# A change to a kernel

A Trainium2 kernel in Tile. Each change is traced through the code before it is run; then its result is given, and at the end why.

## The inputs

From the reference program:

~~~python
D_MODEL = 1024
BATCH = 1
SEQ = 512
DEPTH = 1
MEM_LEN = 256
EPS = 1e-6
BRANCH_WIDTH = 512
N_BRANCH = 3
A_WIDTH = BRANCH_WIDTH
A_HEADS = 8
A_HEAD_DIM = A_WIDTH // A_HEADS
A_CONV = 4
RG_C = 8.0
B_HEADS = 4
B_DK = BRANCH_WIDTH // B_HEADS
B_DV = BRANCH_WIDTH // B_HEADS
B_CONV = 4
B_CHUNK = 64
C_WIDTH = BRANCH_WIDTH
C_GROUP = 16
C_GROUPS = C_WIDTH // C_GROUP
C_STATE = 64
X_HEADS = 4
X_HEAD_DIM = D_MODEL // X_HEADS
D_FF = 3 * D_MODEL
FFN_CONV = 3
IN_SPLITS = (A_WIDTH, A_WIDTH,
             B_HEADS * B_DK, B_HEADS * B_DK,
             B_HEADS * B_DV, B_HEADS * B_DV,
             B_HEADS, B_HEADS,
             C_WIDTH,
             N_BRANCH * D_MODEL)
D_IN = sum(IN_SPLITS)
kernel_name = "hybrid_rglru_deltanet_s5_block"
~~~

The reference program's inputs, by name, type and shape:

~~~text
x: float32 [1, 512, 1024]
mem: float32 [1, 256, 1024]
mix_norm: float32 [1, 1024]
w_in: float32 [1, 1024, 6664]
b_gate: float32 [1, 3072]
a_conv_w: float32 [1, 4, 512]
a_conv_b: float32 [1, 512]
a_w_r: float32 [1, 8, 64, 64]
a_b_r: float32 [1, 512]
a_w_i: float32 [1, 8, 64, 64]
a_b_i: float32 [1, 512]
a_lam: float32 [1, 512]
b_conv_w: float32 [1, 4, 1536]
b_a_log: float32 [1, 4]
b_dt_bias: float32 [1, 4]
b_norm: float32 [1, 128]
c_lam_re: float32 [1, 32, 64]
c_lam_im: float32 [1, 32, 64]
c_log_dt: float32 [1, 32]
c_b_re: float32 [1, 32, 64, 16]
c_b_im: float32 [1, 32, 64, 16]
c_c_re: float32 [1, 32, 16, 64]
c_c_im: float32 [1, 32, 16, 64]
c_d: float32 [1, 512]
c_glu_w: float32 [1, 512, 512]
c_glu_b: float32 [1, 512]
w_branch: float32 [1, 3, 512, 1024]
w_out: float32 [1, 1024, 1024]
xa_norm: float32 [1, 1024]
mem_norm: float32 [1, 1024]
xa_w_q: float32 [1, 1024, 1024]
xa_w_kv: float32 [1, 1024, 2048]
xa_w_o: float32 [1, 1024, 1024]
ffn_norm: float32 [1, 1024]
ffn_w_up: float32 [1, 1024, 6144]
ffn_conv_w: float32 [1, 3, 6144]
ffn_conv_b: float32 [1, 6144]
ffn_w_down: float32 [1, 3072, 1024]
final_norm: float32 [1024]
~~~

## The kernel

This version passes the check below. Parts that the changes do not touch are left out, as marked.

~~~python
from contextlib import ExitStack
import numpy as np
import concourse.bass as bass
import concourse.tile as tile
from concourse import mybir
F32 = mybir.dt.float32
F32R = mybir.dt.float32r
AF = mybir.ActivationFunctionType
ALU = mybir.AluOpType
AX = mybir.AxisListType
EPS = 1e-6
GA_N = (2, 2, 0)
CH = 1.14
LV = 0.91
XW = 30.0
VW = 10.0
GW = 20.0
SPD = 30.0
NW = 20.0
MY = 8.0
RW = 9.69
IY = 1.6
VY = 2.41
RY = 2.6
M0 = 2.86
HY = 2.79
HRW = 4.0
TY = 2.4
NS, NP, WB = 18, 2, 3
WARM = 6
XA, GA, Q_, K_, V_, Z_ = 0, 4, 8, 12, 16, 20
# ... lines 32 to 64 left out
ORDER = weight_order()
class Layout:
    def __init__(self, items):
        self.off = {}
        n = 0
        for name, w in items:
            self.off[name] = (n, w)
            n += w
        self.n = n
PAR = Layout([
# ... lines 75 to 80 left out
CST = Layout([("ident", 128), ("ones", 128), ("triu", 128), ("pm", 128), ("nm", 128),
              ("q32", 64)])
class Kern:
    def __init__(self, ctx, tc, ap):
        self.tc, self.nc, self.ap = tc, tc.nc, ap
        self.sd = tc.nc.sync
        p = lambda name, bufs=1, **k: ctx.enter_context(tc.tile_pool(name=name, bufs=bufs, **k))
        self.cpool = p("const")
# ... lines 89 to 91 left out
        self.slots = p("slots", NS)
        self.tmp = p("tmp", 10)
        self.small = p("small", 2)
        self.ps = p("psm", 4, space=bass.MemoryType.PSUM)
# ... lines 96 to 102 left out
    def slot(self, name, dt=F32):
        return self.slots.tile([128, 2048], dt, tag="slot", name=name)
    def t512(self, name, dt=F32):
        return self.tmp.tile([128, 512], dt, tag="t", name=name)
    def psm(self, name):
        return self.ps.tile([128, 512], F32, tag="m", name=name)
    def psd(self, name):
        return self.pd.tile([128, 512], F32, tag="d", name=name)
    def par(self, name):
        o, w = PAR.off[name]
        return self.P[:, o:o + w]
    def cst(self, name):
        o, w = CST.off[name]
        return self.C[:, o:o + w]
    def act(self, out, in_, func=AF.Copy, **k):
        return self.nc.scalar.activation(out=out, in_=in_, func=func, **k)
    def tt(self, out, a, b, op, eng=None):
        return (eng or self.nc.vector).tensor_tensor(out=out, in0=a, in1=b, op=op)
    def ts(self, out, a, s1, s2=None, op0=ALU.mult, op1=None, eng=None):
        e = eng or self.nc.vector
        if op1 is None:
            return e.tensor_scalar(out=out, in0=a, scalar1=s1, scalar2=None, op0=op0)
        return e.tensor_scalar(out=out, in0=a, scalar1=s1, scalar2=s2, op0=op0, op1=op1)
    def stt(self, out, a, s, b, op0, op1):
        return self.nc.vector.scalar_tensor_tensor(out=out, in0=a, scalar=s, in1=b, op0=op0, op1=op1)
    def mm(self, out, lhsT, rhs, start, stop):
        return self.nc.tensor.matmul(out, lhsT=lhsT, rhs=rhs, start=start, stop=stop)
    def tr(self, out, in_):
        return self.nc.tensor.transpose(out, in_, self.cst("ident"))
    def start(self, g):
        e = [g, 0.0]
        self.gens.append(e)
        return e
    def pump(self, us):
        for e in list(self.gens):
            e[1] -= us
            while e[1] <= 0:
                try:
                    e[1] += next(e[0]) or 2.6
                except StopIteration:
                    self.gens.remove(e)
                    break
    def drain(self, e):
        while e in self.gens:
            self.pump(1.3)
    def mms(self, ps, ws, xs, first=True, last=True, pump=True):
        nk = len(ws)
        us = 0.216 * ps.shape[-1] / 512
# ... lines 151 to 160 left out
    def mms3(self, ps, w, e, x, first, last):
        p = self.passes([z[:, e * 128:(e + 1) * 128] for z in w], x)
        for q, (l, r) in enumerate(p):
            self.mm(ps, l, r, first and q == 0, last and q == 2)
    def w_dma(self, upto):
        while self.dma_i < min(upto, len(ORDER)):
            i = self.dma_i
            t = self.raw.tile([128, 1024], F32, tag="raw", name=f"raw{i}")
            self.nc.sync.dma_start(out=t, in_=self.ap["wts"][i])
            self.rawt[i] = t
            self.dma_i += 1
    def w_split(self, upto):
        while self.split_i < min(upto, len(ORDER)):
            i = self.split_i
            self.w_dma(i + 1)
            r = self.rawt.pop(i)
            h = self.whi.tile([128, 1024], F32R, tag="hi", name=f"whi{i}")
            l = self.wlo.tile([128, 1024], F32R, tag="lo", name=f"wlo{i}")
            self.act(h, r)
            self.tt(l, r, h, ALU.subtract)
            self.wt[i] = (h, l)
            self.split_i += 1
    def wnext(self, key, ahead=WB - 1):
        i = self.wi
        assert ORDER[i] == key, (ORDER[i], key)
        self.wi += 1
        self.w_split(i + 1 + ahead)
        self.w_dma(self.split_i + 1)
        return self.wt.pop(i)
    @staticmethod
    def passes(w, x):
        (wh, wl), (xh, xl) = w, x
        return [(wh, xh), (wh, xl), (wl, xh)]
    def group(self, keys, xs, n=512, late=1, pump=True, kouter=False):
        nk = len(xs)
        out = []
        ws = [self.wnext(k, ahead=max(0, WB - len(keys))) for k in keys] if len(keys) > 1 else None
# ... lines 198 to 206 left out
        return pss
    def split(self, hi, lo, src, scale=1.0):
        if isinstance(scale, float) and scale == 1.0:
            ins = self.act(hi, src)
            self.tt(lo, src, hi, ALU.subtract)
        else:
            ins = self.act(hi, src, scale=scale)
            self.stt(lo, src, scale, hi, ALU.mult, ALU.subtract)
        return ins
    def kx(self, name):
        t = [self.slot(f"{name}{i}") for i in range(2)]
        self.xs = t
        return [t[k // 4][:, (k % 4) * 512:(k % 4 + 1) * 512] for k in range(8)]
    def kslots(self, name, nk=8, n=512, dt=F32R):
        per = 2048 // n
        hs = [self.slot(f"{name}h{i}", dt) for i in range((nk + per - 1) // per)]
        ls = [self.slot(f"{name}l{i}", dt) for i in range((nk + per - 1) // per)]
        v = lambda s, k: s[k // per][:, (k % per) * n:(k % per + 1) * n]
        return [(v(hs, k), v(ls, k)) for k in range(nk)]
    def sumsq(self, acc, k, x, nk, n=512, apart=0, eng=None):
        s = acc if k == 0 else self.t512("sq")[:, :n]
        self.act(s, x, AF.Square)
        if k > 0 and k < nk - apart:
            self.tt(acc, acc, s, ALU.add, eng)
        return s
    def rstd(self, parts, n=512, bc=True, name="r", copy=True, pin=False):
        nt = n // 128
        ps = self.psd("ssp")
# ... lines 235 to 238 left out
        rt = self.small.tile([128, 4], F32, tag="rt", name="rt")
# ... lines 240 to 246 left out
    def bcast_rows(self, rt, name, copy=True):
# ... lines 248 to 252 left out
        ps = self.psd("rbp")
# ... lines 254 to 256 left out
        rb = self.small.tile([128, 512], F32, tag="rb", name="rb", bufs=1)
        self.act(rb[:, :nt * 128], ps[:, :nt * 128])
        return rb
    def run(self):
        nc = self.nc
        cp = self.cpool
        self.P = cp.tile([128, PAR.n], F32, name="par")
        self.C = cp.tile([128, CST.n], F32, name="cst")
        x = self.kx("x")
        self.eps = cp.tile([128, 1], F32, name="eps")
        xin = self.ap["xT"]
        w01 = [self.raw.tile([128, 1024], F32, tag="raw", name=f"raw{i}") for i in range(2)]
        for k in range(8):
# ... lines 270 to 272 left out
            if k % 2 == 0:
                for i in range(2):
                    c = slice(k * 128, k * 128 + 256)
                    nc.sync.dma_start(out=w01[i][:, c], in_=self.ap["wts"][i, :, c])
        self.dma_i = 2
        nc.sync.dma_start(out=self.C, in_=self.ap["cst"])
        z = self.t512("z")
        nc.vector.memset(z, 0.0)
        ps = self.psd("warm")
        for i in range(WARM):
            self.mm(ps[:, :256], z[:, :128], z[:, :256], True, True)
        nc.vector.memset(self.eps, EPS)
        self.pads = []
        for i in range(NP):
            t = cp.tile([128, 515], F32, name=f"pad{i}")
            nc.vector.memset(t[:, 0:3], 0.0)
            self.pads.append(t)
        self.padi = 0
        par5 = self.s5_params()
# ... lines 292 to 294 left out
        hl = [(self.whi.tile([128, 1024], F32R, tag="hi", name=f"whi{i}"),
               self.wlo.tile([128, 1024], F32R, tag="lo", name=f"wlo{i}")) for i in range(2)]
        for k in range(8):
            self.split(*xg[k], x[k], self.par("g_mix")[:, k:k + 1])
            if k % 2 == 0:
                c = slice(k * 128, k * 128 + 256)
                for i in range(2):
                    self.split(hl[i][0][:, c], hl[i][1][:, c], w01[i][:, c])
        self.wt = {0: hl[0], 1: hl[1]}
        self.split_i = 2
        for k in range(8):
            self.sumsq(acc, k, x[k], 8)
        pss = self.group([("uc", 0), ("uc", 1)], xg, kouter=True, pump=False)
        pss += self.group([("uc", 2)], xg, pump=False)
        rt, rb = self.rstd([acc])
        self.mixer(x, xg, rb, pss, par5)
    def conv(self, ps, taps, nt, bias, out, rb=None):
        t = self.pads[self.padi % NP]
        self.padi += 1
        if rb is None:
            self.act(t[:, 3:], ps)
        else:
            self.tt(t[:, 3:], ps, rb, ALU.mult)
        if bias is None:
            self.act(out, t[:, 3:], AF.Copy, scale=taps[:, nt - 1:nt])
        else:
            self.act(out, t[:, 3:], AF.Identity, scale=taps[:, nt - 1:nt], bias=bias)
        for j in range(nt - 1):
            o = 3 - (nt - 1) + j
            self.stt(out, t[:, o:o + 512], taps[:, j:j + 1], out, ALU.mult, ALU.add)
    def mixer(self, x, xg, rb, pss, par5):
        nc = self.nc
        cp = self.cpool
        bcw = self.par("b_cw")
        self.sub_done = self.dgates_done = self.s5_done = self.br0_done = self.z_done = False
        self.mg = None
        self.uperm = self.slot("uperm")
        def s5_delta():
            yield from par5
            yield from self.s5()
            self.s5_done = True
        self.start(s5_delta())
        for i in range(4):
            ps = pss[i] if i < 3 else self.group([("uc", i)], xg)[0]
            nrj = lambda a: a.rearrange("p (n r j) -> p n r j", r=2, j=4)
            self.tt(self.uperm[:, i * 512:(i + 1) * 512].rearrange("p (j r n) -> p n r j", r=2, j=4), nrj(ps), nrj(rb), ALU.mult)
        h = self.kslots("h")
        for k in range(8):
            tk = self.t512("ht")
            self.stt(tk, x[k], self.par("g_mix")[:, k:k + 1], rb, ALU.mult, ALU.mult)
            self.split(*h[k], tk)
        self.kraw, self.qraw, self.vraw = self.slot("kraw"), self.slot("qraw"), self.slot("vraw")
        def qkv_evac(ps, t, rb=None):
            dst, h = {K_: self.kraw, Q_: self.qraw, V_: self.vraw}[t // 4 * 4], t % 4
            a = self.t512("cv")
            w = t - Q_
            self.conv(ps, bcw[:, w * 4:w * 4 + 4], 4, None, a, rb)
            self.act(dst[:, h * 512:(h + 1) * 512], a, AF.Silu)
        for t in list(range(K_, K_ + 4)) + list(range(Q_, Q_ + 4)) + list(range(V_, V_ + 4)):
            early = K_ <= t < K_ + 3
            ps = self.group([("in", t)], xg if early else h)[0]
            qkv_evac(ps, t, rb if early else None)
            if t == K_ + 3:
                self.wg = [cp.tile([128, 256], F32, name=f"wg{i}") for i in range(2)]
                for i in range(2):
                    self.wg_dma(i)
            if t == Q_:
# ... lines 362 to 365 left out
                for k in range(8):
                    for q in range(2):
                        self.mm(pb[:16], w3[:, k, :16], h[k][q], k == 0 and q == 0, k == 7 and q == 1)
                    self.pump(0.43)
                bt = self.t512("bt")[0:16]
# ... lines 371 to 374 left out
                self.ba = cp.tile([128, 4, 8], F32, name="ba")
# ... lines 376 to 383 left out
        for i in range(4):
# ... lines 385 to 390 left out
            self.act(ga, ps, AF.Gelu_apprx_tanh)
            rgs.append(self.start(self.rglru(i, xf, ga)))
            if i == 1:
                self.z = self.slot("z")
# ... lines 395 to 398 left out
        hbg = cp.tile([128, 24], F32, name="hbg")
# ... lines 400 to 403 left out
        def gates(br, mp):
            tg = []
            for j in range(2):
                m = 2 * mp + j
                ps = self.group([("gate", br * 8 + m)], h)[0]
                u = tga[:, m * 512:(m + 1) * 512] if br == 0 and m < 4 else self.t512("gu")
                self.act(u, ps, AF.Tanh, scale=0.5, bias=hbg[:, br * 8 + m:br * 8 + m + 1])
                tg.append(u)
            return tg
        for br in (0, 2, 1):
            tgs = [gates(br, mp) for mp in range(GA_N[br])] if br != 1 else []
            if br == 0:
                for g in rgs:
                    self.drain(g)
                y = self.ya
            elif br == 2:
# ... lines 420 to 424 left out
                y = self.yc
            else:
                while self.mg is None:
                    self.pump(1.3)
# ... lines 429 to 434 left out
            for mp in range(4):
                tg = tgs[mp] if mp < len(tgs) else gates(br, mp)
                w = self.wnext(("br", br, mp))
                for j in range(2):
# ... lines 439 to 441 left out
                    if br == 0:
                        self.stt(mv(m), tg[j], 1.0, ps, ALU.add, ALU.mult)
                    else:
                        t = self.t512("pr")
                        self.stt(t, tg[j], 1.0, ps, ALU.add, ALU.mult)
                        self.stt(mv(m), t, 0.5 if br == 2 else 1.0, mv(m), ALU.mult, ALU.add)
                    if br == 1:
                        self.split(*msp[m], mv(m))
        self.x = self.kx("x1")
        self.residual("out", msp, 0.5, "g_xa", first=True)
        self.attention()
    def residual(self, key, xs, scale, gname, first=False):
        acc = self.t512("acc2")
        xg = None
        groups = [[0, 1]] + [[m] for m in range(2, 8)]
        for g in groups:
            pss = self.group([(key, m) for m in g], xs, pump=False)
            for m, ps in zip(g, pss):
                if first:
                    x0 = self.t512("x0")
                    self.nc.sync.dma_start(out=x0, in_=self.ap["xT"][:, m])
                else:
                    x0 = self.x[m]
                self.stt(self.x[m], ps, scale, x0, ALU.mult, ALU.add)
                if xg is None:
                    xg = self.kslots("xg")
# ... lines 468 to 470 left out
    def delta(self):
        nc = self.nc
        sm = lambda name, w, dt=F32: self.cpool.tile([128, w], dt, name=name)
# ... lines 474 to 476 left out
        vtok = self.vraw
        ss = sm("ss", 32)
        for ti, (src, dst) in enumerate(((self.kraw, None), (self.qraw, None), (self.vraw, vtok))):
            for h in range(4):
                ps = self.psd("trp")
# ... lines 482 to 484 left out
                if ti < 2:
                    jk = self.t512("junk")
                    for n in range(4):
                        c = slice(n * 128, (n + 1) * 128)
                        self.act(jk[:, c], ps[:, c], AF.Square,
                                 accum_out=ss[:, ti * 16 + h * 4 + n:ti * 16 + h * 4 + n + 1])
                if ti == 2:
                    self.act(hv(dst, h), ps)
        rk, rq, nrk, br, nbr = (sm(n, 16) for n in ("rk", "rq", "nrk", "bvr", "nbr"))
        self.act(ss, ss, AF.Sqrt, bias=self.eps)
        nc.vector.reciprocal(out=ss, in_=ss)
        rk = ss[:, 0:16]
        self.ts(rq, ss[:, 16:32], 128 ** -0.5)
        self.ts(nrk, rk, -1.0)
        while not self.dgates_done:
            yield
# ... lines 501 to 512 left out
        for h in range(4):
# ... lines 514 to 516 left out
            R = E = hv(Rs, h)
            D, DT = self.t512("D"), self.t512("DT")
# ... lines 519 to 523 left out
            self.act(E, R, AF.Exp)
            self.act(D, D, AF.Exp, scale=-1.0)
            self.act(DT, DT, AF.Exp)
            pk, pq = self.psd("pk"), self.psd("pq")
            for n in range(4):
                c = slice(n * 128, (n + 1) * 128)
                self.mm(pk[:, c], un(self.kraw, h, n), un(self.kraw, h, n), True, True)
                self.mm(pq[:, c], un(self.kraw, h, n), un(self.qraw, h, n), True, True)
            yield 0.5
            for n in range(4):
                c = slice(n * 128, (n + 1) * 128)
                self.stt(un(nA, h, n), pk[:, c], nbr[:, h * 4 + n:h * 4 + n + 1], D[:, c], ALU.mult, ALU.mult)
            self.tt(hv(qk, h), pq, DT, ALU.mult)
            self.act(hv(ktok, h), pt)
# ... lines 538 to 542 left out
        dA = self.dr.tile([16, 4, 32, 32], F32, name="dA")
        dX = self.dr.tile([2, 16, 4, 32, 16], F32, name="dX")
# ... lines 545 to 554 left out
        yield NW
        nc.vector.memset(nB[:, 0::33], 1.0)
        for h in range(4):
            self.tt(u4(hv(ktok, h)), u4(hv(ktok, h)), kd[:, h * 4:h * 4 + 4].unsqueeze(2).to_broadcast([128, 4, 128]), ALU.mult)
        b3 = nB.rearrange("p (i j) -> p i j", i=32)
        x3 = X32.rearrange("p (i j) -> p i j", i=32)
        for i in range(1, 32):
            nj, nc_ = (i, i) if i < 16 else (i + 1, 16)
            o = tm[:, :nj * nc_].rearrange("p (c j) -> p c j", c=nc_)
            self.tt(o, b3[:, i, :nj].unsqueeze(1).to_broadcast([128, nc_, nj]),
                    x3[:, :nj, :nc_].rearrange("p j c -> p c j"), ALU.mult)
            nc.vector.tensor_reduce(out=x3[:, i, :nc_], in_=o, axis=AX.X, op=ALU.add)
            if i % 3 == 0 or i > 16:
                yield IY
# ... lines 569 to 571 left out
        X = self.slot("X")
        self.gz(X, 0.0)
        xv = X.rearrange("p (u c) -> p u c", u=16)
        for b in range(4):
            for s in range(2):
                c = 32 * b + 16 * s
                nc.gpsimd.dma_start(out=xv[32 * b:32 * b + 32, :, c:c + 16], in_=dX[s, :, b].rearrange("u i j -> i u j"))
        Z = self.Zi = self.slot("Zi")
        self.sub_done = True
        yield XW
        for h in range(4):
            nc.vector.transpose(hv(Z, h), hv(X, h))
        msk = self.cst("q32")
        u8 = lambda t: t.rearrange("p (u c) -> p u c", u=8)
        sec = lambda t: t.rearrange("p (k s c) -> p k s c", s=2, c=32)[:, :, 1, :]
        Qt = []
        for gi in range(2):
# ... lines 589 to 594 left out
            Q = self.t512("Qt")
            self.tt(u8(Q[:96]), u8(ps[:96]), msk[:96].unsqueeze(1).to_broadcast([96, 8, 64]), ALU.mult)
            Qt.append(Q)
        for gi in range(2):
            ps = self.psd("Zp")
# ... lines 600 to 604 left out
            self.tt(zs, zs, ps[:96].rearrange("p (u k c) -> p u k c", u=8, c=32), ALU.add)
        lo, up = slice(0, 64), slice(64, 128)
        lo8 = lambda t, g: t[lo, g * 1024:(g + 1) * 1024].rearrange("p (u c) -> p u c", u=8)
        for gi in range(2):
# ... lines 609 to 614 left out
        for gi in range(2):
# ... lines 616 to 620 left out
            Q = self.t512("Qt")
            self.act(Q[lo], ps[lo])
            Qt.append(Q)
        for gi in range(2):
            ps = self.psd("Zp")
# ... lines 626 to 635 left out
        S = None
        vt = lambda n: vtok.rearrange("p (h n c) -> p h n c", h=4, n=4)[:, :, n, :]
        for n in range(4):
            r = self.t512("r")
            r3 = r.rearrange("p (h c) -> p h c", h=4)
            if S is not None:
# ... lines 642 to 645 left out
                for h in range(4):
                    self.stt(r3[:, h], pm[:, h * 128:(h + 1) * 128], nrk[:, h * 4 + n:h * 4 + n + 1], vt(n)[:, h], ALU.mult, ALU.add)
            else:
                nc.vector.tensor_copy(r3, vt(n))
            pv = self.psd("vn")
            for h in range(4):
# ... lines 652 to 655 left out
            if n < 3:
                pS = self.psd("Sp")
                for h in range(4):
                    c = slice(h * 128, (h + 1) * 128)
                    self.mm(pS[:, c], un(kdec, h, n), vn[:, c], True, True)
            po = self.psd("op")
            for h in range(4):
                c = slice(h * 128, (h + 1) * 128)
                if S is not None:
                    self.mm(po[:, c], un(qeT, h, n), S[:, c], True, False)
                self.mm(po[:, c], un(qk, h, n), vn[:, c], S is None, True)
            yield CH
            if n < 3:
                Sn = self.t512("S")
                for h in range(4):
                    c = slice(h * 128, (h + 1) * 128)
                    if S is None:
                        nc.vector.tensor_copy(Sn[:, c], pS[:, c])
                    else:
                        self.stt(Sn[:, c], S[:, c], gt[:, h * 4 + n:h * 4 + n + 1], pS[:, c], ALU.mult, ALU.add)
                S = Sn
            self.act(ov(n), po.rearrange("p (h c) -> p h c", h=4))
            jk = self.t512("junk")
            for h in range(4):
                self.act(jk[:, h * 128:(h + 1) * 128], un(qeT, h, n), AF.Square,
                         accum_out=oss[:, n * 4 + h:n * 4 + h + 1])
        rqn = rq.rearrange("p (h n) -> p n h", h=4)
        o3 = oss.rearrange("p (n h) -> p n h", n=4)
        self.tt(o3, o3, rqn, ALU.mult)
        self.tt(o3, o3, rqn, ALU.mult)
        self.act(oss, oss, AF.Sqrt, scale=1.0 / 128, bias=self.eps)
        nc.vector.reciprocal(out=oss, in_=oss)
        self.tt(o3, o3, rqn, ALU.mult)
        yield 6
# ... lines 690 to 692 left out
        for n in range(4):
# ... lines 694 to 698 left out
            yield
            self.stt(full.rearrange("p (h n c) -> p h n c", h=4, n=4)[:, :, n, :],
                     ps.rearrange("p (h c) -> p h c", h=4), self.par("b_norm"), z3[:, :, n, :], ALU.mult, ALU.mult)
        for h in range(4):
            self.split(*yb[h], hv(full, h))
        self.yb = yb
    def gt(self, out, a, b, op):
        return self.pin(self.nc.gpsimd.tensor_tensor(out=out, in0=a, in1=b, op=op))
    def gs(self, out, a, s1, s2=None, op0=ALU.mult, op1=None):
        return self.pin(self.ts(out, a, s1, s2, op0, op1, eng=self.nc.gpsimd))
    def gz(self, out, v=0.0):
        return self.pin(self.nc.gpsimd.memset(out, v))
    def pin(self, ins):
        self.tc.keep_in_program_order(ins)
        return ins
    def exp(self, out, x, k, r, e):
        M = 12582912.0
# ... lines 716 to 731 left out
    def delta_gates(self):
        sm = lambda name, w: self.cpool.tile([128, w], F32, name=name)
# ... lines 734 to 736 left out
        bv = lambda t: t.rearrange("p (h n) -> p h n", h=4)
        self.act(bv(beta), ba[:, :, 0:4].rearrange("p c h -> p h c"), AF.Tanh, scale=0.5)
        self.gs(xs[:, 16:20], self.par("a_lam"), -1.0)
        self.gs(t[:, 20:24], self.par("b_alog"), 1.0)
        self.gs(beta, beta, 0.5, 0.5, ALU.mult, ALU.add)
        self.gt(bv(xs[:, :16]), ba[:, :, 4:8].rearrange("p c h -> p h c"),
                self.par("b_dtb").unsqueeze(2).to_broadcast([128, 4, 4]), ALU.add)
        x, w = xs[:, :20], slice(0, 20)
        self.gs(t[:, w], x, 0.0, -2.0, ALU.max, ALU.mult)
        self.gt(t[:, w], t[:, w], x, ALU.add)
# ... lines 747 to 749 left out
        yield SPD
        self.pin(self.nc.vector.reciprocal(out=s, in_=s))
        self.gt(s, s, t[:, w], ALU.mult)
        self.gt(s2, s, s, ALU.mult)
# ... lines 754 to 778 left out
        self.gcd = self.dr.tile([16, 128], F32, name="gcd")
# ... lines 780 to 782 left out
    def wg_dma(self, i):
        self.sd.dma_start(out=self.wg[i % 2], in_=self.ap["wrg"][i])
    def rglru(self, i, xf, ga):
        nc = self.nc
        c = slice(i, i + 1)
        wg = self.wg[i % 2]
        yield 6
# ... lines 790 to 795 left out
        t, u, a, b = (self.t512(f"rg{q}") for q in range(4))
        self.act(t, pr, AF.Tanh, scale=0.5, bias=self.hbr[:, c])
        self.act(b, pi, AF.Tanh, scale=0.5, bias=self.hbi[:, c])
        self.act(a, t, AF.Exp, scale=self.n4[:, c], bias=self.n4[:, c])
        self.act(u, t, AF.Tanh, scale=self.s4[:, c], bias=self.s4[:, c])
        self.act(t, a, AF.Square)
        self.stt(b, b, 1.0, xf, ALU.add, ALU.mult)
        yield 2.6
        self.stt(u, t, 1.0, u, ALU.add, ALU.mult)
        self.act(u, u, AF.Sqrt, scale=0.25)
        nc.vector.memset(u[:, 0:1], 0.5)
        yield 2.6
        self.tt(b, b, u, ALU.mult)
        nc.vector.tensor_tensor_scan(out=t, data0=a, data1=b, initial=0.0, op0=ALU.mult, op1=ALU.add)
        self.tt(t, t, ga, ALU.mult)
        yield 1.3
        self.split(*self.ya[i], t)
    def s5_params(self):
# ... lines 814 to 816 left out
        def sm(w):
            o = _o[0]
            _o[0] += w
            assert _o[0] <= 2048
            return s5p[:, o:o + w]
        self.s5P = self.cpool.tile([128, 304], F32, name="s5P")
        self.BC = self.slot("BC")
        lr, li, ld = self.par("lam_re"), self.par("lam_im"), self.par("log_dt")
        W = 32
# ... lines 826 to 831 left out
        M = 12582912.0
# ... lines 833 to 836 left out
        c3 = float(np.float32(2 * np.pi - 6.28125 - 0.0019350051879882812))
        for j, c in enumerate((c1, c2, c3)):
            gs(t1, k, -c)
            gt(r, t1, r if j else th, ALU.add)
        gs(r, r, 3.1415925, -3.1415925, ALU.min, ALU.max)
        self.exp(rho, x, t1, t2, dt)
        yield 0
        self.sd.dma_start(out=self.BC, in_=self.ap["bc"])
        self.pin(self.act(tnh, x, AF.Tanh, scale=0.5))
        self.pin(self.act(sn, r, AF.Sin))
        self.pin(self.act(hs, r, AF.Sin, scale=0.5))
        gt(hs, hs, hs, ALU.mult)
        gs(hs, hs, 2.0)
# ... lines 850 to 854 left out
        AR, AI = sm(5 * W), sm(5 * W)
# ... lines 856 to 861 left out
        def cmul(outr, outi, xr, xi, yr, yi, n):
            v = lambda t: t[:, :n * W].rearrange("p (t g) -> p t g", t=n)
            b = lambda t: t.unsqueeze(1).to_broadcast([128, n, W])
            gt(v(T1), xr, b(yr), ALU.mult)
            gt(v(T2), xi, b(yi), ALU.mult)
            gt(outr, v(T1), v(T2), ALU.subtract)
            gt(v(T1), xr, b(yi), ALU.mult)
            gt(v(T2), xi, b(yr), ALU.mult)
            gt(outi, v(T1), v(T2), ALU.add)
# ... lines 871 to 877 left out
        yield 14
        self.pin(nc.vector.reciprocal(out=dn, in_=dn))
        gt(t1, ar1, lr, ALU.mult)
        gt(t2, ai, li, ALU.mult)
# ... lines 882 to 887 left out
        FR, FI = sm(4 * W), sm(4 * W)
        v4 = lambda t: t.rearrange("p (t g) -> p t g", t=4)
        cmul(v4(FR), v4(FI), a3[:, 0:4], i3[:, 0:4], fr, fi, 4)
        lo, up = slice(0, 64), slice(64, 128)
        Q1, Q2 = T1, T2
        gs(Q1[lo], FR[lo], 1.0)
# ... lines 894 to 924 left out
        for rows, s in ((lo, 0), (up, 1)):
            for z, t in enumerate((cs, sn, rho)):
                gs(self.s5P[rows, 256 + 16 * z:272 + 16 * z], ev(t)[rows, s], 1.0)
    def s5_tables(self):
        gt, gs = self.gt, self.gs
        u_re, u_im, rho = (self.s5P[:, 256 + 16 * z:272 + 16 * z] for z in range(3))
        rot = self.slot("rot")
        C, S = (t.rearrange("p (q m) -> p q m", q=16) for t in (rot[:, :1024], rot[:, 1024:]))
        self.s5R = (C, S, rho)
        self.gz(C[:, :, 0], 1.0)
        self.gz(S[:, :, 0], 0.0)
        gs(C[:, :, 1], u_re, 1.0)
        gs(S[:, :, 1], u_im, 1.0)
        self.s5_double(1, 16, gt)
    def s5_double(self, n, top, tt):
        C, S, _ = self.s5R
        K1, K2 = (self.t512(z).rearrange("p (q m) -> p q m", q=16) for z in ("k1", "k2"))
        while n < top:
            w = min(n, 63 - n)
            a, b = slice(1, w + 1), slice(n + 1, n + w + 1)
            bc = lambda t: t[:, :, n:n + 1].to_broadcast([128, 16, w])
            k1, k2 = K1[:, :, :w], K2[:, :, :w]
# ... lines 947 to 953 left out
    def s5(self):
        nc = self.nc
        lo, up = slice(0, 64), slice(64, 128)
        Br, Bi, CC = (self.BC[:, i * 512:(i + 1) * 512] for i in range(3))
        Cr, Ci = (self.BC[:, 1536 + i * 256:1792 + i * 256].rearrange("p (q c) -> p q c", c=16) for i in range(2))
        ud = self.dr.tile([32, 16, 4, 128], F32, name="ud")
# ... lines 960 to 962 left out
        Q1, Q2 = self.s5Q
        self.act(CC[up], CC[up], scale=-1.0)
        yield 6
        U = self.slot("U")
# ... lines 967 to 973 left out
        G = self.s5G
        for e in range(4):
            g8 = slice(8 * e, 8 * e + 8)
            o, tv = (t.rearrange("p (g t c) -> p g t c", g=8, t=4) for t in (Vt[:, e * 512:(e + 1) * 512], self.t512("s5t")))
            pv = lambda p: p.rearrange("p (t g) -> p g t", t=4)[:, g8, ::-1].unsqueeze(3).to_broadcast([128, 8, 4, 16])
# ... lines 979 to 987 left out
        for e in range(5):
# ... lines 989 to 993 left out
            if e > 0:
                pvs = [self.psd("pv5") for _ in range(2)]
                for i in range(2):
# ... lines 997 to 1001 left out
                    yield VY
            else:
                yield VY
            if e < 4:
                g4 = G[e // 2].rearrange("p (q i s k) -> p q i s k", q=8, i=2, s=2)[:, 4 * (e % 2):4 * (e % 2) + 4]
                p4 = ps.rearrange("p (q i k) -> p q i k", q=4, i=2)
                for s, rows in enumerate((lo, up)):
                    self.act(g4[rows, :, :, s], p4[rows])
            if e > 0:
                q4 = slice(4 * (e - 1), 4 * e)
                pn = [t.rearrange("p (q r n) -> p r q n", q=4, r=2) for t in pvs]
                for i in range(2):
# ... lines 1014 to 1023 left out
        F = [self.slot("F0"), self.slot("F1")]
        for t in F:
            self.gz(t, 0.0)
        kd = self.dr.tile([16, 32, 4, 16], F32, name="kd5")
# ... lines 1028 to 1032 left out
        T = self.slot("T")
# ... lines 1034 to 1043 left out
        for k, e in ((0, 0), (1, 0), (0, 1), (1, 1)):
            q8 = slice(8 * e, 8 * e + 8)
            ta, tb = (self.t512(n).rearrange("p (q t c) -> p q t c", q=8, t=4) for n in ("fa", "fb"))
            pv = lambda i: pa[:, i].rearrange("p t q -> p q t")[:, q8].unsqueeze(3).to_broadcast([128, 8, 4, 16])
            cv = lambda c: c[:, q8].unsqueeze(2).to_broadcast([128, 8, 4, 16])
            self.tt(ta, pv(k), cv(Cr), ALU.mult)
            self.tt(tb, pv(k + 1), cv(Ci), ALU.mult)
            for s, rows in enumerate((lo, up)):
                self.tt(f5[k][rows, s, q8], ta[rows], tb[rows], ALU.add)
            yield 2.6
# ... lines 1054 to 1063 left out
        for e in range(4):
            q4 = slice(4 * e, 4 * e + 4)
            ta, tb = (self.t512(n).rearrange("p (o q n) -> p o q n", o=2, q=4) for n in ("ra", "rb5"))
            b2 = lambda t: t[:, q4].unsqueeze(1).to_broadcast([128, 2, 4, 64])
            D = self.t512("D5")[:, :256].rearrange("p (q m) -> p q m", q=4)
# ... lines 1069 to 1076 left out
            for o in range(2):
                nc.vector.tensor_tensor_scan(out=fl(ta[:, o]), data0=fl(D), data1=fl(wd[:, o, q4]),
                                             initial=0.0, op0=ALU.mult, op1=ALU.add)
            yield TY
# ... lines 1081 to 1086 left out
        Y = T
        yd = self.dr.tile([32, 16, 4, 128], F32, name="yd")
        for e in range(4):
            q4 = slice(4 * e, 4 * e + 4)
            H = [self.t512(f"H{i}") for i in range(2)]
            h4 = [t.rearrange("p (q r n) -> p r q n", q=4, r=2) for t in H]
# ... lines 1093 to 1105 left out
            for u in range(4):
                c = slice((4 * e + u) * 128, (4 * e + u + 1) * 128)
                d = slice(u * 128, (u + 1) * 128)
                self.mm(ps[:, d], F[0][:, c], H[0][:, d], True, False)
                self.mm(ps[:, d], F[1][:, c], H[1][:, d], False, False)
                self.mm(ps[:, d], T[:, c], U[:, c], False, True)
                yield 0.65
            self.act(Y[:, e * 512:(e + 1) * 512], ps)
# ... lines 1114 to 1121 left out
        for i in range(4):
# ... lines 1123 to 1125 left out
            self.sd.dma_start(out=uu, in_=ud[8 * i:8 * i + 8].rearrange("g c j n -> (g c) (j n)"))
            us.append(uu)
        yield 5
        self.ygs = self.kslots("ygs", 4)
        for i in range(4):
            c = slice(i * 512, (i + 1) * 512)
            self.stt(yp[:, c], us[i], self.par("c_d")[:, i:i + 1], yp[:, c], ALU.mult, ALU.add)
            self.act(yp[:, c], yp[:, c], AF.Gelu_apprx_tanh)
            self.split(*self.ygs[i], yp[:, c])
            yield 1.3
    def glu(self):
        hb = self.cpool.tile([128, 4], F32, name="hglu")
        self.gs(hb, self.par("glu_b"), 0.5)
        yc = self.kslots("yc", 4)
        for mp in range(2):
            w = self.wnext(("glu", mp))
            for j in range(2):
# ... lines 1143 to 1145 left out
                t, y = self.t512("gl"), self.t512("yg")
                self.act(t, ps, AF.Tanh, scale=0.5, bias=hb[:, m:m + 1])
                self.tt(y, *self.ygs[m], ALU.add)
                self.stt(t, t, 1.0, y, ALU.add, ALU.mult)
                pn = lambda a: a.rearrange("p (j r n) -> p n r j", r=2, j=4)
                nj = lambda a: a.rearrange("p (n r j) -> p n r j", r=2, j=4)
                self.split(nj(yc[m][0]), nj(yc[m][1]), pn(t))
        self.yc = yc
    def mem_keys(self, mem):
        self.ks = self.kslots("ks", 8, 256)
        for m in range(8):
            ps = self.group([("wk", m)], self.mg, n=256)[0]
            self.drain(mem)
            t = self.t512("kt")[:, :256]
            self.tt(t, ps[:, :256], self.rbm[:, :256], ALU.mult)
            self.split(*self.ks[m], t)
    def mem_values(self):
        vs = [[self.slot(f"vs{a}{b}", F32R) for b in range(1)] for a in range(2)]
        vh, vl = self.vs = vs[0][0], vs[1][0]
        for c in range(2):
            pss = [self.psm("psv") for _ in range(2)]
            for kp in range(4):
                w = self.wnext(("wv", c, kp))
                for k2 in range(2):
                    k = kp * 2 + k2
                    a = [t[:, k2 * 512:(k2 + 1) * 512] for t in w]
                    for mt in range(2):
                        b = [t[:, mt * 128:(mt + 1) * 128] for t in self.mg[k]]
                        for q, (l, r) in enumerate(self.passes(b, a)):
                            self.mm(pss[mt], l, r, k == 0 and q == 0, k == 7 and q == 2)
                    self.pump(1.36)
            for mt in range(2):
                d = slice(mt * 1024 + c * 512, mt * 1024 + (c + 1) * 512)
                self.split(vh[:, d], vl[:, d], pss[mt], self.rtm[:, mt:mt + 1])
    def attention(self):
# ... lines 1181 to 1183 left out
        vh, vl = self.vs
        rt, _ = self.rstd([acc], bc=False)
        sc16 = self.small.tile([128, 4], F32, tag="sc16", name="sc16")
        self.ts(sc16, rt, 1.0 / 16)
        qs, os_ = {}, {}
        nmx, sums = (self.cpool.tile([128, 16], F32, name=n) for n in ("nmx", "sums"))
        def two(name):
            t = self.slot(name, F32R)
            c = lambda i: t[:, i * 512:(i + 1) * 512]
            return [(c(0), c(1)), (c(2), c(3))]
        def head(h):
            pt = [self.psd(f"ptr{i}") for i in range(2)]
            probs = []
            for tp in range(2):
                ps = self.psd("sc")
                for t2 in range(2):
                    t = tp * 2 + t2
                    for k in range(2):
                        a = [z[:, t * 128:(t + 1) * 128] for z in qs[h][k]]
                        for q, (l, r) in enumerate(self.passes(a, ks[2 * h + k])):
                            self.mm(ps[:, t2 * 256:(t2 + 1) * 256], l, r, k == 0 and q == 0, k == 1 and q == 2)
                yield
                e = self.t512("prob")
                probs.append(e)
                i0 = h * 4 + tp * 2
                nc.vector.tensor_reduce(out=nmx[:, i0:i0 + 2], in_=ps.rearrange("p (t m) -> p t m", t=2), axis=AX.X, op=ALU.max)
                self.stt(nmx[:, i0:i0 + 2], nmx[:, i0:i0 + 2], -1.0, sc16[:, tp * 2:tp * 2 + 2], ALU.mult, ALU.mult)
                for t2 in range(2):
                    t = tp * 2 + t2
                    self.act(e[:, t2 * 256:(t2 + 1) * 256], ps[:, t2 * 256:(t2 + 1) * 256], AF.Exp,
                             scale=sc16[:, t:t + 1], bias=nmx[:, i0 + t2:i0 + t2 + 1],
                             accum_out=sums[:, i0 + t2:i0 + t2 + 1])
                nc.vector.reciprocal(out=sums[:, i0:i0 + 2], in_=sums[:, i0:i0 + 2])
                self.tt(e.rearrange("p (t m) -> p t m", t=2), e.rearrange("p (t m) -> p t m", t=2),
                        sums[:, i0:i0 + 2].unsqueeze(2).to_broadcast([128, 2, 256]), ALU.mult)
# ... lines 1219 to 1226 left out
            for mt in range(2):
                hi, lo = self.t512("ph", F32R), self.t512("pl", F32R)
                self.split(hi, lo, pt[mt])
                pp.append((hi, lo))
            yield
            os_[h] = two("os")
            for d in range(2):
                ps = self.psd("pv")
                for mt in range(2):
                    o = mt * 1024 + h * 256 + d * 128
                    a = [z[:, o:o + 128] for z in (vh, vl)]
                    for q, (l, r) in enumerate(self.passes(a, pp[mt])):
                        self.mm(ps, l, r, mt == 0 and q == 0, mt == 1 and q == 2)
                yield
                self.split(*os_[h][d], ps)
        for h in range(4):
            keys = [("wq", 2 * h), ("wq", 2 * h + 1)]
            pss = self.group(keys, x1g, late=2) if h == 0 else [self.group([k], x1g)[0] for k in keys]
            qs[h] = two("qs")
            for d in range(2):
# ... lines 1247 to 1252 left out
    def ffn(self):
        nc = self.nc
        xg, acc = self.xg, self.acc
        fw, fb = self.par("f_cw"), self.par("f_cb")
        sl = [self.slot(f"xt{i}") for i in range(2)]
        self.xt = [sl[t // 2][:, (t % 2) * 1024:(t % 2 + 1) * 1024] for t in range(4)]
        self.gfin = self.slot("gfin")[:, :1024]
        nc.sync.dma_start(out=self.gfin, in_=self.ap["gfin"].partition_broadcast(128))
        def by_tokens(c, t):
            ps = self.psd("trf")
            for k in range(4):
                self.tr(ps[:, k * 128:(k + 1) * 128], self.x[4 * c + k][:, t * 128:(t + 1) * 128])
            self.act(self.xt[t][:, c * 512:(c + 1) * 512], ps)
        for half in range(2):
            act = self.kslots("act", 12)
            for i in range(12 * half, 12 * half + 12):
                if i == 0:
                    pss = self.group([("up", 0), ("up", 24)], xg, pump=False)
                    _, self.rb = self.rstd([acc])
                else:
                    pss = [self.group([("up", t)], xg, pump=False)[0] for t in (i, 24 + i)]
                uu = []
                for ps, t in zip(pss, (i, 24 + i)):
                    u = self.t512("fu")
                    self.conv(ps, fw[:, t * 3:t * 3 + 3], 3, fb[:, t:t + 1], u, self.rb)
                    uu.append(u)
                self.act(uu[0], uu[0], AF.Gelu_apprx_tanh)
                self.tt(uu[0], uu[0], uu[1], ALU.mult)
                self.split(*act[i - 12 * half], uu[0])
                if 2 <= i < 10:
                    by_tokens(*divmod(i - 2, 4))
            if half == 0:
                for c in range(2):
                    pss = [(self.psd, self.psm)[c]("psdn") for _ in range(4)]
                    for kp in range(6):
                        w = self.wnext(("down", c, kp))
                        for e in range(2):
                            self.tok_mms(pss, act[2 * kp + e], w, e, kp == 0 and e == 0, kp == 5 and e == 1)
                    for t in range(4):
                        xc = self.xt[t][:, c * 512:(c + 1) * 512]
                        self.tt(xc, pss[t], xc, ALU.add)
        banks = [[(self.psd, self.psm)[c]("psdn") for _ in range(4)] for c in range(2)]
        for q in range(9):
            w = self.wnext(("dn9", q))
            for e in range(2):
                c, k = divmod(2 * q + e, 9)
                self.tok_mms(banks[c], act[k], w, e, k == 0, False)
        ws = [self.wnext(("dn3", q)) for q in range(3)]
        ss, bs, rs = (self.cpool.tile([128, n], F32, name=f"fin{n}") for n in (8, 4, 5))
        dummy = self.act(rs[:, 4:5], self.eps, AF.Sqrt)
        self.tc.keep_in_program_order(dummy)
        for t in range(4):
            ys = []
            for c in range(2):
                ps = banks[c][t]
                for k in range(3):
                    a = [z[:, t * 128:(t + 1) * 128] for z in act[9 + k]]
                    m = [z[:, c * 512:(c + 1) * 512] for z in ws[k]]
                    for q, (l, r) in enumerate(self.passes(a, m)):
                        self.mm(ps, l, r, False, k == 2 and q == 2)
                xc = self.xt[t][:, c * 512:(c + 1) * 512]
                self.tt(xc, ps, xc, ALU.add)
                jk = self.t512("sq")
                self.act(jk, xc, AF.Square, accum_out=ss[:, 2 * t + c:2 * t + c + 1])
                if c == 0:
                    self.ts(bs[:, t:t + 1], ss[:, 2 * t:2 * t + 1], 1.0 / 1024, EPS, ALU.mult, ALU.add)
                y = self.t512("y")
                self.tt(y, xc, self.gfin[:, c * 512:(c + 1) * 512], ALU.mult)
                ys.append(y)
            r = rs[:, t:t + 1]
            self.act(r, ss[:, 2 * t + 1:2 * t + 2], AF.Sqrt, scale=1.0 / 1024, bias=bs[:, t:t + 1])
            nc.vector.reciprocal(out=r, in_=r)
            self.act(ys[0], ys[0], scale=r)
            nc.scalar.dma_start(out=self.ap["out"][t * 128:(t + 1) * 128, :512], in_=ys[0])
            self.ts(ys[1], ys[1], r)
            nc.sync.dma_start(out=self.ap["out"][t * 128:(t + 1) * 128, 512:], in_=ys[1])
    def tok_mms(self, pss, a, w, e, first, last):
        m = [z[:, e * 512:(e + 1) * 512] for z in w]
        for t, ps in enumerate(pss):
            for q, (l, r) in enumerate(self.passes([z[:, t * 128:(t + 1) * 128] for z in a], m)):
                self.mm(ps, l, r, first and q == 0, last and q == 2)
    def mem_prep(self):
        nc = self.nc
        while not self.sub_done:
            yield
        sl = [self.slot(f"mg{i}", F32R) for i in range(2)]
        mg = [tuple(sl[k // 4][:, (2 * (k % 4) + z) * 256:(2 * (k % 4) + z + 1) * 256] for z in range(2)) for k in range(8)]
        acc = self.t512("macc")[:, :256]
        ms = [self.t512("mem") for _ in range(4)]
        for i, m in enumerate(ms):
            nc.scalar.dma_start(out=m, in_=self.ap["memT"][:, i * 512:(i + 1) * 512])
        yield MY
        for k in range(8):
            xk = ms[k // 2][:, k % 2 * 256:(k % 2 + 1) * 256]
            ins = self.split(*mg[k], xk, self.par("g_mem")[:, k:k + 1])
            if k == 0:
                self.tc.keep_in_program_order(ins)
            self.sumsq(acc, k, xk, 8, 256)
            if k % 2:
                yield 1.0
        self.gz(self.Zi[:, :1])
        self.mg = mg
        rt, _ = self.rstd([acc], n=256, bc=False)
        yield RY
        rb = self.bcast_rows(rt[:, :2], "rm")
        self.rtm = self.cpool.tile([128, 2], F32, name="rtm")
        self.rbm = self.cpool.tile([128, 256], F32, name="rbm")
        nc.vector.tensor_copy(self.rtm, rt[:, :2])
        nc.vector.tensor_copy(self.rbm, rb[:, :256])
def body(tc, ap):
    with ExitStack() as ctx:
        Kern(ctx, tc, ap).run()
def tiles_of(inputs):
    f = lambda a: np.ascontiguousarray(a, dtype=np.float32)
    w_in, w_br, w_glu = inputs["w_in"][0], inputs["w_branch"][0], inputs["c_glu_w"][0]
    kv, up, dn = inputs["xa_w_kv"][0], inputs["ffn_w_up"][0], inputs["ffn_w_down"][0]
    def lt(w, c0, k0=0, nk=8):
        return w[k0 * 128:(k0 + nk) * 128, c0:c0 + 128].reshape(nk, 128, 128).transpose(1, 0, 2)
    out = np.empty((len(ORDER), 128, 1024), np.float32)
    for i, key in enumerate(ORDER):
        t, o = key[0], out[i]
        if t == "in":
# ... lines 1375 to 1383 left out
        elif t in ("br", "glu"):
            w = w_br[key[1]] if t == "br" else w_glu
            for j in range(2):
                o.reshape(128, 2, 4, 128)[:, j] = lt(w, (2 * key[-1] + j) * 128, nk=4)
# ... lines 1388 to 1401 left out
        elif t == "dn3":
            o[:] = dn[(21 + key[1]) * 128:(22 + key[1]) * 128]
        else:
            w = {"out": inputs["w_out"], "wq": inputs["xa_w_q"], "wo": inputs["xa_w_o"]}[t][0]
            o.reshape(128, 8, 128)[:] = lt(w, key[1] * 128)
# ... lines 1407 to 1410 left out
    def put(name, a):
        o, w = CST.off[name]
        c[:, o:o + w] = a
# ... lines 1414 to 1422 left out
def host_arrays(inputs):
    inputs = {k: np.asarray(v) for k, v in inputs.items()}
    par = np.zeros((128, PAR.n), np.float32)
    def put(name, a):
        o, w = PAR.off[name]
        par[:, o:o + w] = np.asarray(a).reshape(128, w)
# ... lines 1429 to 1441 left out
    put("b_alog", np.tile(inputs["b_a_log"][0], (128, 1)))
    put("b_dtb", np.tile(inputs["b_dt_bias"][0], (128, 1)))
# ... lines 1444 to 1448 left out
    put("lam_re", np.tile(inputs["c_lam_re"][0].T, (2, 1)))
    put("lam_im", np.tile(inputs["c_lam_im"][0].T, (2, 1)))
    put("log_dt", np.tile(inputs["c_log_dt"][0], (128, 1)))
    wrg = np.zeros((128, 2, 4, 128), np.float32)
    for j, w in enumerate((inputs["a_w_r"][0], inputs["a_w_i"][0])):
        for h in range(8):
            s = slice((h % 2) * 64, (h % 2) * 64 + 64)
            wrg[s, j, h // 2, s] = w[h]
    two = lambda a: np.tile(a.reshape(64, 512), (2, 1))
# ... lines 1458 to 1462 left out
    return {
# ... lines 1464 to 1469 left out
        "bc": np.ascontiguousarray(bc),
        "gfin": np.ascontiguousarray(inputs["final_norm"]).reshape(1024),
    }
def kernel(**inputs):
    import concourse.bacc as _bacc
    from concourse.bass_utils import run_bass_kernel_spmd as _run
    arrays = host_arrays(inputs)
    nc = _bacc.Bacc("TRN2", target_bir_lowering=False, num_devices=1, dynamic_dma_scratch_size=4096)
    ap = {n: nc.dram_tensor(n, a.shape, F32, kind="ExternalInput").ap() for n, a in arrays.items()}
    ap["out"] = nc.dram_tensor("out", (512, 1024), F32, kind="ExternalOutput").ap()
    with tile.TileContext(nc, schedule_with_timeline_sim=True) as tc:
        body(tc, ap)
    r = _run(nc, [arrays], core_ids=[0])
    return np.ascontiguousarray(r.results[0]["out"]).reshape(1, 512, 1024)
~~~

## The check

Each version is built for the chip and then run in the instruction-level simulator with its race detector on. The run must end, and the outputs must be finite and agree with the reference within bounds. A version can fail by a data race, a semaphore race, a deadlock, NaN or inf, wrong values, a read of memory that it has not written, or a refusal by the build. The simulator fills memory that was never written with NaN and refuses most reads of bytes that still belong to an earlier tile. Tile gives a tile its slot at its first write; tiles of one tag take their slots in the order in which the code first writes them, while other ready work may be reordered; a deadlock over slots is found when the kernel is built. The race detector takes semaphore waits and drains, with what follows from them, as order. Queue order serves between TensorE's matmuls and transposes, except in the row-tile case below; on another engine it does not order a compute instruction's write after an earlier compute instruction's read, whatever the distance. It also counts as data races, when nothing orders them, two engines on one PSUM bank and 32-partition quadrant, reads included; two matmuls from different row tiles of one tiling mode into one bank and quadrant; and two Pool instructions in which different Q7 cores both read or both write the same 16 partitions, the cores being counted from each operand's start partition. A wait on an engine's compute instruction covers its earlier compute instructions. Most reads of SBUF or PSUM bytes last written under another tensor's name are refused, padding included.

## Change 1, to the kernel above

~~~diff
--- before.py
+++ after.py
@@ -1298,34 +1298,36 @@
                 c, k = divmod(2 * q + e, 9)
                 self.tok_mms(banks[c], act[k], w, e, k == 0, False)
         ws = [self.wnext(("dn3", q)) for q in range(3)]
-        ss, bs, rs = (self.cpool.tile([128, n], F32, name=f"fin{n}") for n in (8, 4, 5))
+        ss, bs, rs = (self.cpool.tile([128, n], F32, name=f"fin{n}") for n in (12, 12, 5))
         dummy = self.act(rs[:, 4:5], self.eps, AF.Sqrt)
         self.tc.keep_in_program_order(dummy)
         for t in range(4):
-            ys = []
-            for c in range(2):
-                ps = banks[c][t]
+            r, bias = rs[:, t:t + 1], self.eps
+            xt = self.xt[t]
+            cuts = (0, 512, 1024) if t < 3 else (0, 512, 768, 1024)
+            for n, c in enumerate(slice(*z) for z in zip(cuts, cuts[1:])):
+                ps = banks[c.start // 512][t][:, c.start % 512:c.start % 512 + c.stop - c.start]
                 for k in range(3):
                     a = [z[:, t * 128:(t + 1) * 128] for z in act[9 + k]]
-                    m = [z[:, c * 512:(c + 1) * 512] for z in ws[k]]
-                    for q, (l, r) in enumerate(self.passes(a, m)):
-                        self.mm(ps, l, r, False, k == 2 and q == 2)
-                xc = self.xt[t][:, c * 512:(c + 1) * 512]
-                self.tt(xc, ps, xc, ALU.add)
+                    for q, (l, m) in enumerate(self.passes(a, [z[:, c] for z in ws[k]])):
+                        self.mm(ps, l, m, False, k == 2 and q == 2)
+                self.tc.keep_in_program_order(self.tt(xt[:, c], ps, xt[:, c], ALU.add))
                 jk = self.t512("sq")
-                self.act(jk, xc, AF.Square, accum_out=ss[:, 2 * t + c:2 * t + c + 1])
-                if c == 0:
-                    self.ts(bs[:, t:t + 1], ss[:, 2 * t:2 * t + 1], 1.0 / 1024, EPS, ALU.mult, ALU.add)
-                y = self.t512("y")
-                self.tt(y, xc, self.gfin[:, c * 512:(c + 1) * 512], ALU.mult)
-                ys.append(y)
-            r = rs[:, t:t + 1]
-            self.act(r, ss[:, 2 * t + 1:2 * t + 2], AF.Sqrt, scale=1.0 / 1024, bias=bs[:, t:t + 1])
-            nc.vector.reciprocal(out=r, in_=r)
-            self.act(ys[0], ys[0], scale=r)
-            nc.scalar.dma_start(out=self.ap["out"][t * 128:(t + 1) * 128, :512], in_=ys[0])
-            self.ts(ys[1], ys[1], r)
-            nc.sync.dma_start(out=self.ap["out"][t * 128:(t + 1) * 128, 512:], in_=ys[1])
+                i = 3 * t + n
+                self.act(jk[:, :c.stop - c.start], xt[:, c], AF.Square, accum_out=ss[:, i:i + 1])
+                if c.stop < 1024:
+                    self.stt(bs[:, i:i + 1], ss[:, i:i + 1], 1.0 / 1024, bias, ALU.mult, ALU.add)
+                    bias = bs[:, i:i + 1]
+                if n == 0:
+                    y = self.t512("y")
+                    self.tt(y, xt[:, c], self.gfin[:, c], ALU.mult, nc.gpsimd)
+            self.act(r, ss[:, i:i + 1], AF.Sqrt, scale=1.0 / 1024, bias=bias)
+            self.tc.keep_in_program_order(nc.vector.reciprocal(out=r, in_=r))
+            self.act(y, y, scale=r)
+            nc.scalar.dma_start(out=self.ap["out"][t * 128:(t + 1) * 128, :512], in_=y)
+            y = self.t512("y1")
+            self.tc.keep_in_program_order(self.stt(y, xt[:, 512:], r, self.gfin[:, 512:], ALU.mult, ALU.mult))
+            nc.sync.dma_start(out=self.ap["out"][t * 128:(t + 1) * 128, 512:], in_=y)
     def tok_mms(self, pss, a, w, e, first, last):
         m = [z[:, e * 512:(e + 1) * 512] for z in w]
         for t, ps in enumerate(pss):
~~~

### Trace

1. The diff, in order.
   - Allocation line: the widths in the `self.cpool` comprehension go from (8, 4, 5) to (12, 12, 5). The names come from `f"fin{n}"`.
   - Loop head: `r`, `bias = self.eps`, `xt`, and `cuts` with two pieces for t < 3 and three for t = 3. `ps` becomes a column range of `banks[..][t]`.
   - Matmuls: same passes over `act[9 + k]` and `ws[k]`, cut to `c`. The loop name `m` replaces `r`.
   - The add into `xt[:, c]` on Vector is pinned. Square uses tag "t" (`sq`) and `ss[:, i]` with i = 3t+n.
   - `bs[:, i]` is now made by `stt` with `bias` as in1, on each piece except the last.
   - `y` for the first half moves to Pool. The second half is one `stt` into `y1`. The Sqrt, reciprocal and DMAs use the new names.

2. Indices. For t=0: n=0 gives c=0:512 and i=0; n=1 gives c=512:1024 and i=1. For t=2: i=6 and 7. For t=3: i=9, 10 and 11, with c=0:512, 512:768 and 768:1024. The largest index 11 fits width 12. `r = rs[:, 3:4]` fits width 5, and column 4 stays with the dummy.

3. Arithmetic. At t=0, bs[0] = ss[0]/1024 + eps, then r = sqrt(ss[1]/1024 + bs[0]). At t=3, bs[9] = ss[9]/1024 + eps, bs[10] = ss[10]/1024 + bs[9], and r uses ss[11] and bs[10]. This is the same mean square plus EPS. `self.eps` is memset in `run`, so in1 has been written. Values are right if the instructions can run.

4. Does the narrowed PSUM write at t=3 lose an accumulation? The `dn9` loop started each bank with `k == 0`, through `first and q == 0`, at 512 columns. Here every matmul passes `False`. `banks[1][3][:, 0:256]` takes nine matmuls, then `[:, 256:512]` takes nine. No new `first_mm` clears bits, and the Trainium skill's "PSUM — Partial Sum Buffer" says a stop flag has no observable effect on the hardware. On the hardware, the columns of the second piece still have their bits set, so they add.

5. Does Vector reading columns 0:256 collide with TensorE writing 256:512 of the same bank? Both touch one tensor, `banks[1][3]`, and Tile serialises a same-bank pair of two engines within a tensor. The second nine matmuls wait for the add. No conflict.

6. Is the Pool multiply legal? `self.tt(y, xt[:, c], self.gfin[:, c], ALU.mult, nc.gpsimd)` has three SBUF operands of [128, 512]. The xt columns were written by the Vector add just before, and Tile supplies the wait. `gfin` is loaded by DMA in `ffn`. Each core works on its own 16 partitions. It closes.

7. Rotation of tag "t" (10 buffers) per t: `sq`, `y`, `sq`, `y1`, with one more `sq` at t=3. The first `y` ends with its DMA on the scalar queue, and `y1` with its DMA on the sync queue. Neither waits for a later tile of the tag, so this rotation alone makes no cycle. The rebound name `y` only loses the Python handle after its DMA has been issued.

8. Shadowing: `for q, (l, m)` no longer overwrites `r`, so `r` is still `rs[:, t:t + 1]` at the Sqrt. The list `[z[:, c] for z in ws[k]]` has widths 512 or 256, matching `ps`. It closes.

9. Names. The comprehension yields three tiles: ss = [128, 12] named "fin12", bs = [128, 12] named "fin12", rs = [128, 5] named "fin5". Before the change they were "fin8", "fin4" and "fin5", all different. The call passes no `tag`. What does the pool use as the tag?

10. The printed code answers this. `self.cpool = p("const")` has bufs=1. The pads are made as `t = cp.tile([128, 515], F32, name=f"pad{i}")` in a loop, under one variable `t`. Both stay in `self.pads` and are used alternately through the whole kernel. The `sm` lambdas create many simultaneously live tiles from one call site, told apart by `name` alone. With one buffer per tag, these can coexist only if the default tag is the given name. The old fin8 and fin4 also lived together from one comprehension. So tiles of the same name in this pool share a tag, and the tag has one slot.

11. Could the repeated name be harmless, as for `t512("sq")`? Those share tag "t" explicitly over ten buffers, and an old one is released when its last access ends. Here tag "fin12" has one buffer, so the second tile gets its slot only after every access of the first is finished.

12. Run it by hand. The first write of `ss` is the Square at t=0, n=0 (`accum_out=ss[:, 0:1]`), and it takes the only "fin12" slot. The next instruction touching the tag is `self.stt(bs[:, 0:1], ss[:, 0:1], 1.0 / 1024, bias, ...)`, the first write of `bs`. It needs the slot, so it waits for the release of `ss`.

13. The release of `ss` depends on all its accessors: this same `stt`, which reads `ss[:, 0:1]`, and later ones up to `self.act(r, ss[:, 11:12], AF.Sqrt, ..., bias=bias)` at t=3. The `stt` must therefore wait for itself. The Sqrt at t=0 reads `bs[:, 0:1]` too, so it cannot go ahead either. No reordering helps, because the cycle is one of data and slot.

14. Could `bs` be written first, or `ss` be free by then? No: the value of `bs` is computed from `ss`, and `ss` is written once in every later trip. Equal widths do not matter; the slot count of one does.

15. Left out: parts of `__init__` and of other functions. The `cpool` line and the final loop are printed in full. Space growth is 64 bytes per partition at most.

16. Weighing. Arithmetic, PSUM bits on the hardware, bank ordering, Pool operands and the "t" rotation all close. One fault is certain on every schedule: two live tiles share the name "fin12" in a one-buffer pool, and the first write of `bs` waits for an `ss` that it reads itself. A slot cycle is found while the kernel is built, before any value or race can be seen. The forecast is a deadlock.

Verdict before the run: it deadlocks (chance of passing: 4 in 100).

### Result

The version deadlocked.

~~~text
DeadlockException: Deadlock detected!
Tile fin12_8339 (needed by I-8354, InstTensorScalarPtr from kernel.py::127) is waiting for a slot of tag 'fin12' (without tag= or offset=, a tile's tag is its name) of pool 'const' (bufs=1); all of that tag's slots are held by fin12_8338.
If the tiles on a line above must be live at the same time, raise bufs= for their tag or give some of them another tag.
  line 1482, in kernel: with tile.TileContext(nc, schedule_with_timeline_sim=True) as tc:
~~~

## Why change 1 failed

Another version passed the same check. Against the failing version:

~~~diff
--- before.py
+++ after.py
@@ -1298,27 +1298,26 @@
                 c, k = divmod(2 * q + e, 9)
                 self.tok_mms(banks[c], act[k], w, e, k == 0, False)
         ws = [self.wnext(("dn3", q)) for q in range(3)]
-        ss, bs, rs = (self.cpool.tile([128, n], F32, name=f"fin{n}") for n in (12, 12, 5))
-        dummy = self.act(rs[:, 4:5], self.eps, AF.Sqrt)
+        ss, bs, rs = (self.cpool.tile([128, 12], F32, name=f"fin{n}") for n in range(3))
+        dummy = self.act(rs[:, 11:12], self.eps, AF.Sqrt)
         self.tc.keep_in_program_order(dummy)
         for t in range(4):
-            r, bias = rs[:, t:t + 1], self.eps
+            r = rs[:, t:t + 1]
             xt = self.xt[t]
-            cuts = (0, 512, 1024) if t < 3 else (0, 512, 768, 1024)
-            for n, c in enumerate(slice(*z) for z in zip(cuts, cuts[1:])):
-                ps = banks[c.start // 512][t][:, c.start % 512:c.start % 512 + c.stop - c.start]
+            for n in range(2):
+                c = slice(n * 512, (n + 1) * 512)
+                ps = banks[n][t]
                 for k in range(3):
                     a = [z[:, t * 128:(t + 1) * 128] for z in act[9 + k]]
                     for q, (l, m) in enumerate(self.passes(a, [z[:, c] for z in ws[k]])):
                         self.mm(ps, l, m, False, k == 2 and q == 2)
                 self.tc.keep_in_program_order(self.tt(xt[:, c], ps, xt[:, c], ALU.add))
                 jk = self.t512("sq")
-                i = 3 * t + n
-                self.act(jk[:, :c.stop - c.start], xt[:, c], AF.Square, accum_out=ss[:, i:i + 1])
-                if c.stop < 1024:
-                    self.stt(bs[:, i:i + 1], ss[:, i:i + 1], 1.0 / 1024, bias, ALU.mult, ALU.add)
+                i = 2 * t + n
+                self.act(jk, xt[:, c], AF.Square, accum_out=ss[:, i:i + 1])
+                if n == 0:
+                    self.stt(bs[:, i:i + 1], ss[:, i:i + 1], 1.0 / 1024, self.eps, ALU.mult, ALU.add)
                     bias = bs[:, i:i + 1]
-                if n == 0:
                     y = self.t512("y")
                     self.tt(y, xt[:, c], self.gfin[:, c], ALU.mult, nc.gpsimd)
             self.act(r, ss[:, i:i + 1], AF.Sqrt, scale=1.0 / 1024, bias=bias)
~~~

The line `ss, bs, rs = (self.cpool.tile([128, n], F32, name=f"fin{n}") for n in (12, 12, 5))` builds each name from the width, so `ss` and `bs` are both called `fin12`. `self.cpool = p("const")` takes the default `bufs=1`. The message supplies the rule: "without tag= or offset=, a tile's tag is its name". Two tiles that are live together therefore share one slot.

At t=0, n=0 the Square writes `ss[:, 0:1]` through `accum_out` and `ss` takes the slot. Then `self.stt(bs[:, i:i + 1], ss[:, i:i + 1], 1.0 / 1024, bias, ALU.mult, ALU.add)` makes the first write of `bs` while reading `ss`. The slot is free only after the last access of `ss`, the t=3 Sqrt on `ss[:, 11:12]`, so the `stt` waits on itself. The message has fin12_8339 waiting on fin12_8338; that these are `bs` and `ss`, and that I-8354 is this `stt`, is likely.

In the first kernel the widths (8, 4, 5) gave three different names, which protected the same construction. The repair writes `name=f"fin{n}") for n in range(3)` with a fixed width of 12, giving fin0, fin1 and fin2. This cures the fault, since each tile has its own slot. The return to two pieces per row tile is not needed for that; the three-piece t=3 form under distinct names is not run.

On a chip. The build stops while the instructions are being ordered, so no program exists and nothing reaches a chip.

The trace in hindsight. The forecast was right, by the true cause. Steps 9 to 13 decided it: equal names, one buffer, and a first write of `bs` that reads `ss`. Step 10 inferred the name-as-tag rule from the pads and the `sm` lambdas; the message now states it.
Step 14 says "`ss` is written once in every later trip". Counted by t, as the trace counts its trips, `ss` is written twice at t=1 and t=2 and three times at t=3; once holds only for trips of the inner loop. The conclusion stands.
Step 7 says of `y` and `y1` that neither waits for a later tile of the tag. That is false for the first `y`: `self.act(y, y, scale=r)` needs `r`, which needs the later Squares, and these write later `sq` tiles of tag "t". At most two such tiles follow `y` before its last use, and the tag has ten buffers, so the step's conclusion of no cycle stands.
Step 15 names left-out lines but rests nothing on them. The build stopped first, so nothing of steps 3 to 8 was run: their PSUM and value claims remain open for the three-piece form.

To carry over. When a change alters numbers from which tile names are formed, write out every resulting name: in an SBUF pool with `bufs=1`, without `tag=`, `offset=` or a `bufs=` of their own, two tiles of one name that must be live together deadlock over the slot.
